# A change to a kernel

A Trainium2 kernel in raw Bass. Each change is traced through the code before it is run; then its result is given, and at the end why.

## The inputs

From the reference program:

~~~python
D_MODEL = 1024
BATCH = 1
SEQ = 128
DEPTH = 2
DEC_BATCH = 1
DEC_SEQ = 512
PAST_LEN = 128
GRID_W = 64
N_HEADS = 8
HEAD_K = 128
HEAD_V = 128
HK = N_HEADS * HEAD_K
HV = N_HEADS * HEAD_V
QKV_W = 2 * HK + HV
N_PROJ = QKV_W + HV + 4 * N_HEADS
CONV_K = 5
CHUNK = 64
POOL_WINDOWS = (2, 4, 8, 16)
N_POOL_GROUPS = 4
GC = D_MODEL // N_POOL_GROUPS
D_FF = 2816
N_EXPERTS = 8
TOP_K = 2
D_FF_E = 1408
N_DN = (DEPTH + 1) // 2
N_POOL = DEPTH // 2
N_DENSE = (DEPTH + 1) // 2
N_MOE = DEPTH // 2
ALPHA = (2.0 * DEPTH) ** 0.25
BETA_INIT = (8.0 * DEPTH) ** -0.25
EPS = 1e-6
kernel_name = 'hybrid_deltanet_pool_dit_step'
_drawn_inputs = setup_inputs
def setup_inputs(seed: int = 0) -> dict:
    key = jax.random.key(seed)
    ks = jax.random.split(key, 32)
    f32 = jnp.float32
    def nrm(k, shape, s):
        return jax.random.normal(k, shape, f32) * s
    dt = jnp.exp(jax.random.uniform(ks[12], (N_DN, 2, N_HEADS), f32, math.log(1e-3), math.log(1e-1)))
    return {
        'x_prompt': nrm(ks[0], (BATCH, SEQ, D_MODEL), 1.0),
        'x_sample': nrm(ks[1], (DEC_BATCH, DEC_SEQ, D_MODEL), 1.0),
        'state_dn': nrm(ks[2], (DEC_BATCH, N_DN, 2, N_HEADS, HEAD_K, HEAD_V), 0.1),
        'c': nrm(ks[3], (DEC_BATCH, D_MODEL), 1.0),
        'c_ctx': nrm(ks[4], (D_MODEL,), 1.0),
        'ada_w': nrm(ks[5], (DEPTH, D_MODEL, 6 * D_MODEL), 0.5 * D_MODEL ** -0.5),
        'ada_b': nrm(ks[6], (DEPTH, 6 * D_MODEL), 0.02),
        'ln_g': 1.0 + nrm(ks[7], (DEPTH, 2, D_MODEL), 0.02),
        'ln_b': nrm(ks[8], (DEPTH, 2, D_MODEL), 0.02),
        'dn_w_in': nrm(ks[9], (N_DN, D_MODEL, N_PROJ), D_MODEL ** -0.5),
        'dn_conv': nrm(ks[10], (N_DN, CONV_K, QKV_W), CONV_K ** -0.5),
        'dn_a_log': jnp.log(jax.random.uniform(ks[11], (N_DN, 2, N_HEADS), f32, 1.0, 16.0)),
        'dn_dt_bias': dt + jnp.log(-jnp.expm1(-dt)),
        'dn_norm_g': 1.0 + nrm(ks[13], (N_DN, HEAD_V), 0.02),
        'dn_w_out': nrm(ks[14], (N_DN, HV, D_MODEL), HV ** -0.5 * BETA_INIT),
        'pool_w': nrm(ks[15], (N_POOL, N_POOL_GROUPS, GC, GC), GC ** -0.5 * BETA_INIT),
        'pool_b': nrm(ks[16], (N_POOL, D_MODEL), 0.02),
        'pool_scale': 1.0 + nrm(ks[17], (N_POOL, D_MODEL), 0.02),
        'ffn_w_gu': nrm(ks[18], (N_DENSE, D_MODEL, 2 * D_FF), D_MODEL ** -0.5),
        'ffn_w_down': nrm(ks[19], (N_DENSE, D_FF, D_MODEL), D_FF ** -0.5 * BETA_INIT),
        'moe_router': nrm(ks[20], (N_MOE, D_MODEL, N_EXPERTS), D_MODEL ** -0.5),
        'moe_w_gu': nrm(ks[21], (N_MOE, N_EXPERTS, D_MODEL, 2 * D_FF_E), D_MODEL ** -0.5),
        'moe_w_down': nrm(ks[22], (N_MOE, N_EXPERTS, D_FF_E, D_MODEL), D_FF_E ** -0.5 * BETA_INIT),
    }
def setup_inputs(seed=0):
    import zlib
    import numpy as np
    out = dict(_drawn_inputs(seed))
    spreads = {}
    factors = {'state_dn': 8.0, 'dn_norm_g': 8.0, 'pool_b': 8.0, 'pool_scale': 8.0}
    for name, (base, spread) in spreads.items():
        noise = np.random.default_rng([zlib.crc32(name.encode()), seed]).standard_normal(out[name].shape)
        drawn = base * np.exp(spread * noise) if base else spread * noise
        out[name] = __import__('jax').numpy.asarray(drawn.astype(out[name].dtype))
    for name, factor in factors.items():
        out[name] = (out[name] * factor).astype(out[name].dtype)
    return out
~~~

## The kernel

This version passes the check below. Parts that the changes do not touch are left out, as marked.

~~~python
from contextlib import ExitStack
import numpy as np
import concourse.bass as bass
from concourse import mybir
F32 = mybir.dt.float32
F32R = mybir.dt.float32r
I32 = mybir.dt.int32
U32 = mybir.dt.uint32
ALU = mybir.AluOpType
ACT = mybir.ActivationFunctionType
AX = mybir.AxisListType
P = 128
D = 1024
KD = D // P
T = 5
NT = T * P
H = 8
# ... lines 18 to 20 left out
WINDOWS = (2, 4, 8, 16)
ALPHA = (2.0 * 2) ** 0.25
EPS = 1e-6
RING = 3
# ... lines 25 to 32 left out
ORDER = (1, 0, 2, 3)
PROJ = (5, 7)
UNITS = 8
# ... lines 36 to 39 left out
IDENT, LT, ONES = range(3)
POOL = 3
N_CONST = POOL + 2 * len(WINDOWS)
LE, GE, GT = range(N_CONST, N_CONST + 3)
LEVEL = GT + 1
HB = P // 2
IDC = LEVEL + LEVELS - 1
N_ALL = IDC + 1
def shape_constants():
# ... lines 49 to 65 left out
    for kind, seg in enumerate((P, GRID_W)):
        for g, w in enumerate(WINDOWS):
            for t in range(P):
                base = t // seg * seg
                lo, hi = max(t - w // 2, base), min(t - w // 2 + w, base + seg)
# ... lines 71 to 73 left out
class Ring:
    def __init__(self):
        self.base = 0
    def slot(self, k):
        return (self.base + k) % RING
    def loaded(self, k, i=0, per=0):
        return 32 * ((self.base + k) // RING + 1) + i * (32 * (per // RING))
# ... lines 81 to 95 left out
def backbone(nc, A, out_prompt, out_sample, out_state, mod_dram, xs_dram, ys_dram, xpark, combo_dram):
    with ExitStack() as ctx:
        def sb(name, shape, dt=F32):
            return ctx.enter_context(nc.sbuf_tensor(name, shape, dt))
        def sem(name):
            return ctx.enter_context(nc.semaphore(name))
        ctx_all = ctx
        ctx = ExitStack()
# ... lines 104 to 108 left out
        ctx = ctx_all
        cm = sb("cm", [P, N_CONST, P])
        x = sb("x", [P, T, D])
        ctx = ExitStack()
        wring_lo = sb("wring_lo", [P, RING, 4, 512], F32R)
        ctx.close()
# ... lines 115 to 121 stand in the diff
        wab = sb("wab", [P, KD, 32])
        rw = sb("rw", [P, KD, 8])
        dtb = sb("dtb", [P, 16])
        alog = sb("alog", [P, 16])
        ngcol = sb("ngcol", [P, 1])
        gates5 = sb("gates5", [P, 12, T, 16])
        ss = sb("ss", [P, 8, T])
        mhalf = sb("mhalf", [P, T])
        lnst = sb("lnst", [P, T, 2, 6])
        lnmv = sb("lnmv", [P, T, 2])
        rstd = sb("rstd", [P, 2, T])
        ln0_raw = sb("ln0_raw", [P, 6, KD])
        ln0_combo = sb("ln0_combo", [P, 4, KD])
        ctx = ExitStack()
        late_mod = sb("late_mod", [P, 2, 512])
        ctx.close()
        ctx = ctx_all
        rt = sb("rt", [P, 12, T, 8])
        before = sb("before", [P, 3, T, 12])
# ... lines 141 to 146 left out
        zeros = sb("zeros", [P, 256])
        ctx = ExitStack()
        cmd = sb("cmd", [P, N_ALL - N_CONST, P])
# ... lines 150 to 152 left out
        xh = sb("xh", [P, KD, NT], F32R)
        xl = sb("xl", [P, KD, NT], F32R)
        cv = sb("cv", [P, 4, 644])
        big = sb("big", [P, H * NT + 2 * NT])
# ... lines 157 to 162 stand in the diff
        sb("below_span_low", [P, 3864])
        span_low = sb("span_low", [P, 2, NT], F32R)
# ... lines 165 to 167 left out
        ctx = ExitStack()
# ... lines 169 to 177 left out
        ctx = ExitStack()
# ... lines 179 to 183 left out
        ctx = ExitStack()
# ... lines 185 to 202 left out
        ctx = ExitStack()
# ... lines 204 to 213 left out
        ctx = ctx_all
        xs_stage = x
        def carve(buf, off, n, **dims):
            ap = buf[:, off:off + n]
            if not dims:
                return ap
# ... lines 220 to 225 stand in the diff
        offd = carve(spare, 0, 2 * NC, d=2, t=NC)
        vt = carve(spare, 640, 2 * NC, d=2, t=NC)
        inv = carve(spare, 1280, 2 * NC, d=2, t=NC)
# ... lines 229 to 237 left out
        xT = carve(scratch, 1944, KD * NT, k=KD, t=NT)
# ... lines 239 to 260 left out
        def mod_acc(g):
            return oT[:, MOD_HOME[g], 0:512] if g < 4 else late_mod[:, g - 4, :]
# ... lines 263 to 266 left out
        def chunk_hi(q):
            return odd_chunk_hi if q % 2 else even_chunk_hi
        def chunk_of(buf, q):
            return buf[:, (KD + q) % RING, 0:2, :].rearrange("p a (b n) -> p (a b) n", n=P)
# ... lines 271 to 274 left out
        PP = [ctx.enter_context(nc.psum_tensor(f"pp{i}", [P, 1024], F32)) for i in range(4)]
        def bank(i):
            return PP[i // 2][:, 512 * (i % 2):512 * (i % 2) + 512]
        names = """consts_in x_in small_in once_ps cond_ready ada_ps ada_sb bias_in mod_out mod_zero
# ... lines 279 to 282 left out
            s_upd sp_ready state_in state_out sqo_done sso_done rno_step og_step ogT_ps oT_ready res_ps res_step
            ln_step ln_rstd poolT_ps poolT_sb pool_ps route_step route_act final_out pool_const
# ... lines 285 to 291 stand in the diff
        F = [{n: sem(f"{n}{l}") for n in ("gu_ps", "sil_done", "h_done", "hT_ps", "hTh_ready", "hTl_ready",
                                          "down_ps", "half_done", "y_copied", "y_out", "xs_in", "xsT_ps",
                                          "xTh_ready", "xTl_ready") if l or n not in ("xs_in", "y_out")} for l in range(2)]
        slot_split = [sem(f"slot_split_{half}") for half in ("first", "second")]
# ... lines 296 to 304 left out
        ident = cm[:, IDENT, :]
# ... lines 306 to 316 left out
        AB0, SPA, SPB, G_, BETA, EG, EK, EL, EKB, TMP, MINUS_EG, T2 = range(12)
        LB, G_LOW = AB0, T2
# ... lines 319 to 341 left out
        def _(sp):
            ring = Ring()
# ... lines 344 to 349 stand in the diff
                if n:
                    return [(dst[:, 0:n, :], src[:, 0:n, :]), (dst[:, n:2 * n, :], src[:, n:2 * n, :])]
                return [(dst[:, :, 0:w], src[:, :, 0:w]), (dst[:, :, w:2 * w], src[:, :, w:2 * w])]
            def fill(k, parts, i=0, per=0, l=None):
                if l is None:
                    sp.wait_ge(S["slot_free"], ring.freed(k, i, per))
                if l == 0 and i == 0 and k < RING:
                    sp.wait_ge(S["slot_free"], ring.freed(k))
                elif l and isinstance(i, int) and i == 0 and 0 < k < RING:
                    sp.wait_ge(S["slot_free"], 2 * (ring_of[0].base + k) + 2 * RING)
                for half, pieces in enumerate(parts(ring.slot(k))):
                    if l is not None:
# ... lines 362 to 384 stand in the diff
                    dst = chunk_of(wring, q)
                    return [quarters(dst[:, 4 * a:4 * a + 4, :], A["dn_w_in"][hd + KD * c][:, 4 * a:4 * a + 4, :])
                            for a in range(2)]
                fill(q, parts)
            def ada_loads(lo, hi):
                for i in range(lo, hi):
                    layer, c0 = MOD_GROUPS[1 + i // 16]
                    k, half = i // 2 % KD, i % 2
                    if i >= RING:
                        sp.wait_ge(S["ada_ps"], 1 + (i - RING) // 2 + 1)
                    sp.dma_start(ada_buf(i), A["ada_w"][layer][k * P:(k + 1) * P, c0 + 1024 * half:c0 + 1024 * half + 1024]
                                 .rearrange("p (b n) -> p b n", b=2)).then_inc(ada_in[i % RING], 16)
            out_ring = Ring()
            out_ring.base = KD + CHUNKS * H
            def out_load(k, half, n, h):
                s = out_ring.slot(k)
                for dst, src in quarters(wring[:, s, 2 * half:2 * half + 2, :],
                                         A["dn_w_out"][0].rearrange("(k p) n -> p k n", p=P)[:, h:h + 2, 512 * n:512 * n + 512]):
                    sp.dma_start(dst, src).then_inc(slot_loaded[s][half], 16)
            def out_skip(k, half):
# ... lines 405 to 412 stand in the diff
            for hd in range(H):
                for b, ahead in enumerate((2, 3, None, 4, 5)):
                    i = 2 * (BURSTS * hd + b) + RING
# ... lines 416 to 419 left out
                    elif ahead and q < CHUNKS * H + RING:
                        k = q - CHUNKS * H
                        sp.wait_ge(S["slot_free"], 2 * (KD + CHUNKS * H + k + 1))
                        out_load(k, 0, 0, 2 * k)
            sp.wait_ge(S["ada_ps"], 1 + BURSTS * H)
# ... lines 425 to 445 left out
            def expert_fill(l, e, k, gu_w, down_w):
                if k < 12:
                    j, a = k // 2, k % 2
                    w = 512 if j < 5 else 256
                    def parts(s):
                        src = [gu_w[4 * j + 2 * a + b] if j < 5 else gu_w[20 + a][:, 512 * b:512 * b + 512] for b in range(2)]
# ... lines 452 to 533 left out
            for k in range(2):
                for split in slot_split:
                    sp.wait_ge(split, k + 1 + 18 * 8 + 36)
                for half in slot_loaded[ring.slot(k)]:
                    sp.sem_inc(half, 32)
# ... lines 539 to 547 left out
        def _(pe):
            ring = Ring()
            pe.sem_inc(S["slot_free"], 2 * RING)
            def slot(k, i=0, per=0):
                for half in slot_loaded[ring.slot(k)]:
# ... lines 553 to 597 stand in the diff
                return slice(HB * t, HB * t + HB)
# ... lines 599 to 602 left out
            def project(h, lo, hi):
                for i in range(lo, hi):
                    pos, k = i // UNITS, i % UNITS
                    b0, b1 = proj_banks(h, pos)
                    q = CHUNKS * h + pos
                    if k == 0:
                        if pos == 0:
                            pe.wait_ge(S["chunk_low_pool"], h + 1)
                        else:
                            pe.wait_ge(S["chunk_low_dve"], 3 * h + pos)
                        if pos == 0 and h:
                            pe.wait_ge(S["ex_ready"], 2 * h)
# ... lines 615 to 621 stand in the diff
                                           start=(k == 0 and n == 0), stop=(k == KD - 1 and n == 2))
                            if k == 0 and (pos or h == 1) and n == 0 and side == 0:
                                mm.then_inc(S["slot_free"], 2)
                    if k == KD - 1:
                        mm.then_inc(S["q_k_v_ps"], 1)
            def mod_burst(b):
                k, out = b % KD, bank(1 + 2 * (b % 2))
                for i in (2 * b, 2 * b + 1):
                    pe.wait_ge(ada_in[i % RING], 16 * (i // RING + 1))
                if b >= 2:
                    pe.wait_ge(S["ada_sb"], b)
# ... lines 633 to 865 left out
            def scan(h):
# ... lines 867 to 911 left out
                solve(h, 4)
# ... lines 913 to 920 stand in the diff
            for kind, (mf, mb) in enumerate(((LE, GE), (GT, LT), (ONES, ONES))):
                pe.matmul(cum[:, kind, :, 0:8], cmat(mf), gf, start=True, stop=True)
                mm = pe.matmul(cum[:, kind, :, 8:16], cmat(mb), gb, start=True, stop=True)
            mm.then_inc(S["once_ps"], 1)
# ... lines 925 to 962 left out
            pe.sem_inc(S["slot_free"], 4)
# ... lines 964 to 975 left out
            pe.sem_inc(S["slot_free"], 4)
# ... lines 977 to 1175 left out
            pe.sem_inc(S["slot_free"], 4)
# ... lines 1177 to 1211 left out
        def _(pool):
# ... lines 1213 to 1264 left out
            def k_decayed(h, d):
# ... lines 1266 to 1268 left out
                elif d == 0:
                    pool.wait_ge(S["gate_step"], 12)
                pool.tensor_tensor(per_tile(kdec(d)), per_tile(kn), col_bc(gcol(EKB, d, h)), ALU.mult)\
# ... lines 1272 to 1278 stand in the diff
            gate_masks(0)
            k_scale(0)
            chunk_low(CHUNKS)
# ... lines 1282 to 1324 left out
            for i in range(T):
                ins = pool.memset(marks[:, :, i], P * i + 0.5 if i else -0.5)
# ... lines 1327 to 1377 left out
        def _(act):
# ... lines 1379 to 1383 left out
            act.sem_inc(F[1]["y_out"], 1)
            act.wait_ge(S["once_ps"], 1)
            act.wait_ge(S["mod_zero"], 2)
            act.activation(cs[:, :, 0:2], PP[3][:, 0:16].rearrange("p (r k) -> p k r", r=2), ACT.Silu)\
                .then_inc(S["cond_ready"], 1)
            def load_bias(g):
                layer, c0 = MOD_GROUPS[g]
                for r in range(2):
                    act.dma_start(mod_rows(g, r), A["ada_b"][layer][c0:c0 + 2048].rearrange("(j n) -> j n", n=512))\
                        .then_inc(S["bias_in"], 16)
            def store_mod(g):
                layer, c0 = MOD_GROUPS[g]
                act.wait_ge(S["ada_sb"], 1 + last_burst(g))
                for r in range(2):
# ... lines 1398 to 1440 stand in the diff
                    act.wait_ge(S["conv_step"], 15 * (h - 1) + 5 * (pos + 1))
                else:
                    act.wait_ge(S["pool_const"], 2)
# ... lines 1444 to 1447 left out
                act.activation(cbuf[:, c, 6 + HALF:6 + NT], bank(b1)[:, 0:HALF], ACT.Copy).then_inc(S["conv_in"], 1)
            def z_silu(h, side):
# ... lines 1450 to 1455 left out
                src = bank(3) if h else bank(side)
# ... lines 1457 to 1547 left out
            def scan(h):
# ... lines 1549 to 1588 left out
                if h + 2 < H:
                    chunk_high(CHUNKS * (h + 2) + 1)
# ... lines 1591 to 1601 stand in the diff
            k_squares(0)
            conv_silu(0, 1)
            act.wait_ge(S["gate_step"], 11)
# ... lines 1605 to 1763 left out
            for t in range(T):
# ... lines 1765 to 1767 left out
                act.activation(pT[:, t % 2, :], PP[t % 2][:, :], ACT.Copy).then_inc(S["poolT_sb"], 1)
            def first_high(k, s):
                act.wait_ge(slot_loaded[ring_of[1].slot(k)][s], ring_of[1].loaded(k))
# ... lines 1771 to 1774 left out
            for t in range(T):
                if t == 3:
                    first_high(1, 0)
                    first_high(1, 1)
# ... lines 1779 to 1789 stand in the diff
            ffn(1)
# ... lines 1791 to 1796 left out
            for t in range(T):
                for i in range(2):
                    act.activation(gate_diag[:, t, i, :], ident, ACT.Copy, scale=gates2[:, i, t:t + 1]).then_inc(S["end_act"], 1)
            for t in range(T):
                square_sum(t)
        @block.vector
# ... lines 1803 to 1855 stand in the diff
            bc16 = lambda a: a.rearrange("p (o h) -> p o h", o=1).to_broadcast([P, T, 16])
            gstep(dve.tensor_tensor(gates5[:, T2, :, :], abv[:, :, 0:16], bc16(dtb[:, :]), ALU.add))
            gstep(dve.scalar_tensor_tensor(gates5[:, SPA, :, :], gates5[:, T2, :, :], -1.0, gates5[:, T2, :, :], ALU.mult, ALU.max))
            dve.wait_ge(S["gate_act"], 4)
# ... lines 1860 to 1866 left out
            dve.wait_ge(S["gate_act"], 5)
            gstep(dve.tensor_scalar(gates5[:, LB, :, :], gates5[:, LB, :, :], -1.0, None, ALU.mult))
            def conv(h, pos, lo, hi):
                c = ORDER[pos]
                a = cv_of(c, h)
                for j in range(lo, hi):
                    wcol = convw[:, j, h + 8 * c:h + 8 * c + 1]
                    if j == 0:
# ... lines 1875 to 1880 left out
                        ins = dve.tensor_scalar(a, cbuf[:, c, 0:644], wcol, None, ALU.mult)
                    else:
                        dve.wait_ge(S["conv_step"], 15 * h + (5 * pos + j))
                        ins = dve.scalar_tensor_tensor(a, cbuf[:, c, j:j + 644], wcol, a, ALU.mult, ALU.add)
# ... lines 1885 to 2024 left out
            def scan(h):
# ... lines 2026 to 2097 left out
                if nx:
                    a_blocks(h + 1, 1)
# ... lines 2100 to 2108 stand in the diff
            dve.wait_ge(S["gate_act"], 6)
            gstep(dve.tensor_tensor(gates5[:, EKB, :, :], gates5[:, BETA, :, :], gates5[:, EK, :, :], ALU.mult))
            gstep(dve.tensor_scalar(gates5[:, MINUS_EG, :, :], gates5[:, EG, :, :], -1.0, None, ALU.mult))
# ... lines 2112 to 2119 left out
            res_n = [0]
            def rstep(ins):
# ... lines 2122 to 2128 stand in the diff
                dve.wait_ge(S["res_ps"], T * n + t + 1)
                v = rstep(dve.tensor_tensor(tmp, bank(out_bank(n, t)), g1_rows[1 if t else 0][:, cols], ALU.mult))
# ... lines 2131 to 2133 left out
                dve.bn_stats(lnst[:, t, n, :], x[:, t, cols]).then_inc(S["ln_step"], 1)
            def h_row(t):
# ... lines 2136 to 2141 left out
                dve.scalar_tensor_tensor(h, x[:, t, :], lnmv[:, t, 0:1], sc2[:, r, :], ALU.subtract, ALU.mult).then_inc(S["h_tiles"], 1)
# ... lines 2143 to 2151 left out
            def add_y(e, a, t):
                b = t if a == 0 or t > 1 else 5 + t
                i = (2 * e + a) * T + t
                cols = slice(512 * a, 512 * a + 512)
# ... lines 2156 to 2328 left out
                dve.scalar_tensor_tensor(xt, xt, lnmv[:, t, 0:1], ag_row, ALU.subtract, ALU.mult).then_inc(S["x2_step"], 1)
                dve.wait_ge(S["x2_step"], 2 * t + 1)
                dve.wait_ge(S["pool_ps"], t + 1)
                dve.scalar_tensor_tensor(xt, xt, rstd[:, 1, t:t + 1], PP[2 + t % 2][:, :], ALU.mult, ALU.add).then_inc(S["x2_step"], 1)
# ... lines 2333 to 2362 left out
            def rts(ins):
                step[0] += 1
                ins.then_inc(S["route_step"], 1)
# ... lines 2366 to 2368 left out
            c8 = lambda a: a.to_broadcast([P, T, 8])
            w8 = slice(4, 12)
            for k in range(2):
# ... lines 2372 to 2378 stand in the diff
            rts(dve.tensor_tensor(rt[:, E_, :, :], lg, c8(rt[:, SUM, :, 0:1]), ALU.subtract))
            dve.wait_ge(S["route_act"], 1)
# ... lines 2381 to 2384 left out
            dve.wait_ge(S["pool_const"], 4)
# ... lines 2386 to 2402 left out
            rts(dve.tensor_tensor(rt[:, SEL, :, :], rt[:, TOP, :, :], rt[:, SECOND, :, :], ALU.add))
            rsync()
# ... lines 2405 to 2411 stand in the diff
            over = flat[:, 320:360].rearrange("p (e i) -> p e i", e=8)
# ... lines 2413 to 2463 left out
                dve.scalar_tensor_tensor(xt, xt, lnmv[:, t, 0:1], norm_row(0), ALU.subtract, ALU.mult).then_inc(S["x2_step"], 1)
                dve.wait_ge(S["x2_step"], 2 * T + 2 * t + 1)
                dve.scalar_tensor_tensor(xt, xt, rstd[:, 1, t:t + 1], norm_row(1), ALU.mult, ALU.add).then_inc(S["x2_step"], 1)
# ... lines 2467 to 2496 left out
_INS = ["x_prompt", "x_sample", "state_dn", "c", "c_ctx", "ada_w", "ada_b", "ln_g", "ln_b", "dn_w_in", "dn_conv",
        "dn_a_log", "dn_dt_bias", "dn_norm_g", "dn_w_out", "pool_w", "pool_b", "pool_scale", "ffn_w_gu",
        "ffn_w_down", "moe_router", "moe_w_gu", "moe_w_down"]
def kernel(**inputs):
    import numpy as _np
    import concourse.bacc as _bacc
    from concourse.bass_utils import run_bass_kernel_spmd as _run
# ... lines 2504 to 2516 stand in the diff
    A["consts"] = nc.dram_tensor("in_consts", arrays["in_consts"].shape, F32, kind="ExternalInput").ap()
    outs = [nc.dram_tensor(n, s, F32, kind="ExternalOutput").ap()
            for n, s in (("y_prompt", (1, P, D)), ("y_sample", (1, 4 * P, D)), ("new_state", (1, 1, 2, H, P, P)))]
    scratch = [nc.dram_tensor(n, s, F32, kind="Internal").ap()
# ... lines 2521 to 2525 left out
~~~

## The check

Each version is built for the chip and then run in the instruction-level simulator with its race detector on. The run must end, and the outputs must be finite and agree with the reference within bounds. A version can fail by a data race, a semaphore race, a deadlock, NaN or inf, wrong values, a read of memory that it has not written, or a refusal by the build. The simulator fills memory that was never written with NaN and refuses most reads of bytes that still belong to an earlier tile.

## Change 1, to the kernel above

~~~diff
--- before.py
+++ after.py
@@ -115,7 +115,7 @@
         ctx = ctx_all
         wring = sb("wring", [P, RING, 4, 512])
         modcol = sb("modcol", [P, 2, 2, KD])
-        condr = sb("condr", [16, P])
+        condr = sb("condr", [32, P])
         cs = sb("cs", [P, KD, 32])
         convr = sb("convr", [120, P])
         convw = sb("convw", [P, 5, 24])
@@ -157,6 +157,10 @@
         scratch = sb("scratch", [P, 15388])
         strict_mask = sb("strict_mask", [P, 2, P], F32R)
         g_high = sb("g_high", [P, T, 16], F32R)
+        ctx.close()
+        ctx = ExitStack()
+        sb("below_first_low", [P, (N_ALL - N_CONST) * P + 6 * P + 2 * KD * NT + 4 * 644])
+        first_low = sb("first_low", [P, KD, P], F32R)
         ctx.close()
         ctx = ExitStack()
         sb("below_scratch", [P, (N_ALL - N_CONST) * P + 6 * P + 2 * KD * NT + 4 * 644 + H * NT + 2 * NT])
@@ -220,6 +224,10 @@
             names = " ".join(dims)
             return ap.rearrange(f"p ({names}) -> p {names}", **dims)
         oT = carve(big, 0, H * NT, h=H, t=NT)
+        first_chunk = carve(big, 0, KD * P, k=KD, c=P)
+        first_rows_sb = carve(big, 2 * NT, 512, i=2, c=256)
+        pick_rows = rstd[:, 0, 0:2]
+        first_bias = lnst.rearrange("p t a b -> p (t a b)")[:, 0:2 * KD].rearrange("p (w k) -> p w k", w=2)
         kn, rhs = carve(big, H * NT, NT), carve(big, H * NT + NT, 2 * P, d=2, t=P)
         NC = T * HB
         spare = x[:, :, :].rearrange("p t d -> p (t d)")
@@ -285,7 +293,7 @@
             xt_upper xs_zero slot_hi hrow_ready xs_scattered x_parked x_back hcol_ps hcol_ready tbl_ready y_in
             end_rows end_act end_res end_out g1_in ln0_rows_in g2_in ln0_in h_tiles
             ln0_x ffn_res ksum raw_in combo_step mid_rows_in gs_in pool_bias_in h2_rows_in
-            a2_in pw_scaled x2_step """.split()
+            a2_in pw_scaled x2_step first_ps first_sb """.split()
         S = {n: sem(n) for n in names}
         slot_loaded = [[sem(f"slot_loaded{i}_{half}") for half in ("first", "second")] for i in range(RING)]
         ada_in = [sem(f"ada_in{i}") for i in range(RING)]
@@ -344,6 +352,7 @@
             sp.dma_start(cm[:, 0:POOL, :], A["consts"][:, 0:POOL, :]).then_inc(S["consts_in"], 16)
             sp.dma_start(condr[0:8, :], A["c_ctx"].rearrange("(k p) -> k p", p=P)).then_inc(S["small_in"], 16)
             sp.dma_start(condr[8:16, :], A["c"][0].rearrange("(k p) -> k p", p=P)).then_inc(S["small_in"], 16)
+            sp.dma_start(condr[16:32, :], A["ada_b"][0][0:2 * D].rearrange("(k p) -> k p", p=P)).then_inc(S["small_in"], 16)
             sp.dma_start(convr[:, :], A["dn_conv"][0].rearrange("j (c p) -> (j c) p", p=P)).then_inc(S["small_in"], 16)
             def quarters(dst, src):
                 n, w = dst.shape[1] // 2, dst.shape[2] // 2
@@ -362,23 +371,18 @@
                         sp.wait_ge(slot_split[half], k + 1 + i * per + 36 * l)
                     for dst, src in pieces:
                         sp.dma_start(dst, src).then_inc(slot_loaded[ring.slot(k)][half], 16)
-            def rows2048(k):
+            def first_columns(k):
                 def parts(s):
-                    return [quarters(wring[:, s, 2 * a:2 * a + 2, :],
-                                     A["ada_w"][0][k * P:(k + 1) * P, 1024 * a:1024 * a + 1024].rearrange("p (b n) -> p b n", b=2))
-                            for a in range(2)]
+                    src = A["ada_first"][k].rearrange("p (a n) -> p a n", a=4)
+                    return [quarters(wring[:, s, 2 * a:2 * a + 2, :], src[:, 2 * a:2 * a + 2, :]) for a in range(2)]
                 return parts
             sp.dma_start(x[:, 0, :], A["x_prompt"][0]).then_inc(S["x_in"], 16)
             sp.dma_start(x[:, 1:T, :], A["x_sample"][0].rearrange("(t p) d -> p t d", p=P)).then_inc(S["x_in"], 16)
+            sp.dma_start(first_chunk, A["dn_w_in"][KD * ORDER[0]]).then_inc(S["x_in"], 16)
+            sp.dma_start(wab[:, :, :], A["dn_w_ab"]).then_inc(S["x_in"], 16)
             for k in range(KD):
-                fill(k, rows2048(k))
+                fill(k, first_columns(k))
             ring.base += KD
-            sp.dma_start(cmd[:, :, :], A["consts"][:, N_CONST:, :]).then_inc(S["consts_in"], 16)
-            sp.dma_start(wab[:, :, :], A["dn_w_ab"]).then_inc(S["small_in"], 16)
-            sp.dma_start(rw[:, :, :], A["moe_router"][0].rearrange("(k p) n -> p k n", p=P)).then_inc(S["small_in"], 16)
-            sp.dma_start(dtb[:, :], A["dn_dt_bias"][0].rearrange("d h -> (d h)").partition_broadcast(P)).then_inc(S["small_in"], 16)
-            sp.dma_start(alog[:, :], A["dn_a_log"][0].rearrange("d h -> (d h)").partition_broadcast(P)).then_inc(S["small_in"], 16)
-            sp.dma_start(ngcol[:, :], A["dn_norm_g"][0].rearrange("(p o) -> p o", o=1)).then_inc(S["small_in"], 16)
             def chunk_fill(q):
                 hd, c = q // CHUNKS, ORDER[q % CHUNKS]
                 def parts(s):
@@ -405,8 +409,13 @@
                 s = out_ring.slot(k)
                 sp.wait_ge(slot_loaded[s][half], out_ring.loaded(k - RING))
                 sp.sem_inc(slot_loaded[s][half], 32)
-            for q in range(RING):
-                chunk_fill(q)
+            chunk_fill(1)
+            sp.dma_start(cmd[:, :, :], A["consts"][:, N_CONST:, :]).then_inc(S["consts_in"], 16)
+            sp.dma_start(rw[:, :, :], A["moe_router"][0].rearrange("(k p) n -> p k n", p=P)).then_inc(S["small_in"], 16)
+            sp.dma_start(dtb[:, :], A["dn_dt_bias"][0].rearrange("d h -> (d h)").partition_broadcast(P)).then_inc(S["small_in"], 16)
+            sp.dma_start(alog[:, :], A["dn_a_log"][0].rearrange("d h -> (d h)").partition_broadcast(P)).then_inc(S["small_in"], 16)
+            sp.dma_start(ngcol[:, :], A["dn_norm_g"][0].rearrange("(p o) -> p o", o=1)).then_inc(S["small_in"], 16)
+            chunk_fill(2)
             ada_loads(0, RING)
             for q in range(RING, 2 + CHUNKS):
                 chunk_fill(q)
@@ -553,45 +562,46 @@
                     pe.wait_ge(half, ring.loaded(k, i, per))
                 return ring.slot(k)
             pe.wait_ge(S["consts_in"], 16)
-            pe.wait_ge(S["small_in"], 48)
-            pe.transpose(PP[3][:, 0:16], condr[:, :], ident[0:16, 0:16]).then_inc(S["once_ps"], 1)
+            pe.wait_ge(S["small_in"], 64)
+            pe.transpose(PP[3][:, 0:32], condr[:, :], ident[0:32, 0:32]).then_inc(S["once_ps"], 1)
             pe.transpose(PP[3][:, 512:632], convr[:, :], ident[0:120, 0:120]).then_inc(S["once_ps"], 1)
-            def transpose_x(lo, hi):
-                for t in range(lo, hi):
-                    if t >= 4:
-                        pe.wait_ge(S["xt_ready"], t - 3)
-                        pe.wait_ge(S["xt_upper"], t - 3)
-                    for k in range(KD):
-                        mm = pe.transpose(PP[t % 4][:, k * P:(k + 1) * P], x[:, t, k * P:(k + 1) * P], ident)
-                    mm.then_inc(S["xt_ps"], 1)
-            pe.wait_ge(S["x_in"], 32)
-            transpose_x(0, 3)
-            pe.wait_ge(S["cond_ready"], 1)
-            for k in range(KD):
-                s = slot(k)
-                for j in range(4):
-                    mm = pe.matmul(bank(6)[32 * j:32 * j + 32, :], cs[:, k, :], wring[:, s, j, :],
-                                   start=(k == 0), stop=(k == KD - 1))
-                mm.then_inc(S["slot_free" if k < KD - 1 else "ada_ps"], 2 if k < KD - 1 else 1)
-            pe.wait_ge(S["ada_ps"], 1)
-            pe.sem_inc(S["slot_free"], 2)
-            ring.base += KD
-            pe.wait_ge(S["mod_zero"], 1)
-            pe.wait_ge(S["ada_sb"], 1)
-            for c in range(4):
-                mm = pe.transpose(bank(7)[:, c * P:(c + 1) * P], mod_acc(0)[:, c * P:(c + 1) * P], ident)
-            mm.then_inc(S["once_ps"], 1)
-            pe.wait_ge(S["modcol_ready"], 1)
-            transpose_x(3, T)
-            pe.wait_ge(S["consts_in"], 32)
-            pe.wait_ge(S["small_in"], 16 * 8)
+            pe.wait_ge(S["x_in"], 64)
             for t in range(T):
-                pe.wait_ge(S["xt_ready"], max(t + 1, 2))
-                pe.wait_ge(S["xt_upper"], max(t + 1, 2))
+                if t >= 2:
+                    pe.wait_ge(S["xt_ready"], t - 1)
+                    pe.wait_ge(S["xt_upper"], t - 1)
                 for k in range(KD):
+                    mm = pe.transpose(PP[t % 2][:, k * P:(k + 1) * P], x[:, t, k * P:(k + 1) * P], ident)
+                mm.then_inc(S["xt_ps"], 1)
+            def first_strips(c):
+                w = wring[:, ring.slot(c), :, :].rearrange("p a (b n) -> p (a b) n", n=256)
+                if c >= 2:
+                    pe.wait_ge(S["first_sb"], c - 1)
+                for i in range(2):
+                    pe.wait_ge(slot_loaded[ring.slot(c)][i], ring.loaded(c))
+                    for j in range(4):
+                        mm = pe.matmul(bank(4)[32 * j:32 * j + 32, 256 * (c % 2):256 * (c % 2) + 256], cs[:, 4 * i + j, :],
+                                       w[:, 4 * i + j, :], start=(i == 0), stop=(i == 1))
+                mm.then_inc(S["first_ps"], 1)
+            def first_columns(c):
+                pe.wait_ge(S["first_sb"], c + 1)
+                pe.sem_inc(S["slot_free"], 2)
+                for w in range(2):
+                    mm = pe.matmul(bank(6)[:, 64 + 4 * c + 2 * w:66 + 4 * c + 2 * w], first_rows_sb[:, c % 2, w * P:(w + 1) * P],
+                                   pick_rows, start=True, stop=True)
+                mm.then_inc(S["once_ps"], 1)
+            def gate_columns(k):
+                if k == 0:
+                    pe.wait_ge(S["xt_ready"], T)
+                    pe.wait_ge(S["xt_upper"], T)
+                    pe.wait_ge(S["pool_const"], 3)
+                    pe.matmul(bank(2)[:, 0:32 * T], ident, zeros[:, 0:32 * T], start=True, stop=False)
+                pe.wait_ge(S["xt_upper"], T + k + 1)
+                for t in range(T):
                     mm = pe.matmul(bank(2)[:, 32 * t:32 * t + 32], xT[:, k, t * P:(t + 1) * P], wab[:, k, :],
-                                   start=(k == 0), stop=(k == KD - 1))
-            mm.then_inc(S["once_ps"], 2)
+                                   start=False, stop=(k == KD - 1))
+                if k == KD - 1:
+                    mm.then_inc(S["once_ps"], 1)
             def tiles(j):
                 return slice(j * P, (j + 1) * P)
             def blk(t):
@@ -615,7 +625,9 @@
                             pe.wait_ge(S["v_ready"], h)
                         elif pos:
                             pe.wait_ge(S["conv_in"], 3 * h + pos)
-                    hi, lo = chunk_hi(q)[:, k, :], chunk_of(wring_lo, q)[:, k, :]
+                    if q == 0:
+                        pe.wait_ge(S["xl_ready"], k + 1)
+                    hi, lo = chunk_hi(q)[:, k, :], chunk_of(wring_lo, q)[:, k, :] if q else first_low[:, k, :]
                     for n, (w, xs) in enumerate(((hi, xh), (hi, xl), (lo, xh))):
                         for side, b in enumerate((b0, b1)):
                             mm = pe.matmul(bank(b)[:, 0:HALF], w, xs[:, k, HALF * side:HALF * (side + 1)],
@@ -913,8 +925,25 @@
                 early(11, 12)
                 z_side(h + 1, 1, 6, 8)
                 adds(h, 4)
-            pe.wait_ge(S["xl_ready"], T)
-            project(0, 0, 3 * UNITS)
+            pe.wait_ge(S["cond_ready"], 1)
+            pe.wait_ge(S["mod_zero"], 3)
+            for c in range(KD):
+                first_strips(c)
+                if c == 5:
+                    for half in slot_loaded[ring.slot(c)]:
+                        pe.sem_inc(half, 32)
+                if c >= 2:
+                    project(0, c - 2, c - 1)
+                first_columns(c)
+                if c == KD - 1:
+                    pe.sem_inc(S["ada_ps"], 1)
+                if c >= 2:
+                    gate_columns(c - 2)
+            ring.base += KD
+            for k in range(KD - 2, KD):
+                project(0, k, k + 1)
+                gate_columns(k)
+            project(0, UNITS, 3 * UNITS)
             pe.wait_ge(S["gate_step"], 6)
             gf, gb = gates5[:, G_, :, 0:8], gates5[:, G_, :, 8:16]
             cum = bank(6)[:, 0:240].rearrange("p (s t h) -> p s t h", s=3, h=16)
@@ -1272,7 +1301,8 @@
                     .then_inc(S["kdec_ready"], 1)
             def chunk_low(q):
                 pool.wait_ge(S["chunk_high"], q + 1)
-                pool.tensor_tensor(chunk_of(wring_lo, q), chunk_of(wring, q), chunk_hi(q)[:, :, :].bitcast(F32), ALU.subtract)\
+                low, whole = (chunk_of(wring_lo, q), chunk_of(wring, q)) if q else (first_low[:, :, :], first_chunk)
+                pool.tensor_tensor(low, whole, chunk_hi(q)[:, :, :].bitcast(F32), ALU.subtract)\
                     .then_inc(S["chunk_low_pool"], 1)
             chunk_low(0)
             pool.wait_ge(S["gate_step"], 10)
@@ -1398,43 +1428,37 @@
                     act.dma_start(mod_dram[layer, r, c0:c0 + 2048].rearrange("(j n) -> j n", n=512), mod_rows(g, r))\
                         .then_inc(S["mod_out"], 16)
             act.wait_ge(S["mod_zero"], 3)
-            for g in range(6):
+            for g in range(1, 6):
                 load_bias(g)
-            def x_high(t):
-                act.wait_ge(S["xt_ready"], t + 1)
-                act.wait_ge(S["xt_upper"], t + 1)
-                act.activation(xh[:, :, t * P:(t + 1) * P], xT[:, :, t * P:(t + 1) * P], ACT.Copy).then_inc(S["xh_ready"], 1)
             def chunk_high(q):
                 s, n = (KD + q) % RING, (KD + q) // RING + 1
-                for half in slot_loaded[s]:
-                    act.wait_ge(half, 32 * n)
+                if q:
+                    for half in slot_loaded[s]:
+                        act.wait_ge(half, 32 * n)
+                else:
+                    act.wait_ge(S["x_in"], 64)
                 if q >= 2:
                     act.wait_ge(S["slot_free"], 2 * RING + 2 * (KD + q - 1))
-                act.activation(chunk_hi(q)[:, :, :], chunk_of(wring, q), ACT.Copy).then_inc(S["chunk_high"], 1)
-            act.wait_ge(S["modcol_ready"], 1)
+                act.activation(chunk_hi(q)[:, :, :], chunk_of(wring, q) if q else first_chunk, ACT.Copy).then_inc(S["chunk_high"], 1)
             for t in range(T):
-                r = 1 if t else 0
                 act.wait_ge(S["xt_ps"], t + 1)
-                for k in range(KD // 2, KD):
-                    ins = act.activation(xT[:, k, t * P:(t + 1) * P], PP[t % 4][:, k * P:(k + 1) * P], ACT.Identity,
+                act.activation(xT[:, KD // 2:KD, t * P:(t + 1) * P], PP[t % 2][:, 512:1024].rearrange("p (k t) -> p k t", t=P),
+                               ACT.Copy).then_inc(S["xt_upper"], 1)
+            chunk_high(0)
+            act.wait_ge(S["xt_ready"], T)
+            act.wait_ge(S["xt_upper"], T)
+            for k in range(KD):
+                act.wait_ge(S["modcol_ready"], k + 1)
+                for r, cols in enumerate((slice(0, P), slice(P, NT))):
+                    ins = act.activation(xT[:, k, cols], xT[:, k, cols], ACT.Identity,
                                          scale=modcol[:, 1, r, k:k + 1], bias=modcol[:, 0, r, k:k + 1])
                 ins.then_inc(S["xt_upper"], 1)
-                if t:
-                    x_high(t - 1)
-            x_high(T - 1)
-            chunk_high(0)
+                act.wait_ge(S["xt_upper"], T + k + 1)
+                act.activation(xh[:, k, :], xT[:, k, :], ACT.Copy).then_inc(S["xh_ready"], 1)
             chunk_high(1)
             act.wait_ge(S["consts_in"], 32)
             for i, m in enumerate((LT, GT)):
                 act.activation(strict_mask[:, i, :], cmat(m), ACT.Copy)
-            act.wait_ge(S["gate_step"], 3)
-            act.activation(gates5[:, SPA, :, :], gates5[:, SPA, :, :], ACT.Exp, scale=-1.0).then_inc(S["gate_act"], 1)
-            act.activation(gates5[:, TMP, :, :], gates5[:, AB0, :, :], ACT.Exp, scale=-1.0).then_inc(S["gate_act"], 1)
-            act.activation(alog[:, :], alog[:, :], ACT.Exp).then_inc(S["gate_act"], 1)
-            act.wait_ge(S["gate_act"], 1)
-            act.activation(gates5[:, SPB, :, :], gates5[:, SPA, :, :], ACT.Ln, bias=1.0).then_inc(S["gate_act"], 1)
-            act.wait_ge(S["gate_step"], 7)
-            act.activation(gates5[:, LB, :, :], gates5[:, TMP, :, :], ACT.Ln).then_inc(S["gate_act"], 1)
             def conv_input(h, pos):
                 act.wait_ge(S["q_k_v_ps"], CHUNKS * h + pos + 1)
                 if h:
@@ -1591,11 +1615,19 @@
                 out_square(h)
             conv_input(0, 0)
             chunk_high(2)
+            act.wait_ge(S["gate_step"], 3)
+            act.activation(gates5[:, SPA, :, :], gates5[:, SPA, :, :], ACT.Exp, scale=-1.0).then_inc(S["gate_act"], 1)
+            act.activation(gates5[:, TMP, :, :], gates5[:, AB0, :, :], ACT.Exp, scale=-1.0).then_inc(S["gate_act"], 1)
+            act.activation(alog[:, :], alog[:, :], ACT.Exp).then_inc(S["gate_act"], 1)
+            act.wait_ge(S["gate_act"], 1)
+            act.activation(gates5[:, SPB, :, :], gates5[:, SPA, :, :], ACT.Ln, bias=1.0).then_inc(S["gate_act"], 1)
+            act.wait_ge(S["gate_step"], 7)
+            act.activation(gates5[:, LB, :, :], gates5[:, TMP, :, :], ACT.Ln).then_inc(S["gate_act"], 1)
             conv_input(0, 1)
             chunk_high(3)
             conv_silu(0, 0)
             conv_input(0, 2)
-            act.wait_ge(S["once_ps"], 6)
+            act.wait_ge(S["once_ps"], 12)
             cum = bank(6)[:, 0:240].rearrange("p (s q) -> p s q", s=3)
             act.activation(gates5[:, EG:EG + 3, :, :].rearrange("p s t h -> p s (t h)"), cum, ACT.Exp)\
                 .then_inc(S["gate_act"], 1)
@@ -1779,11 +1811,11 @@
                 act.wait_ge(S["hcol_ps"], t + 1)
                 act.activation(hcol[:, :, t * P:(t + 1) * P], PP[t % 2][:, :].rearrange("p (k t) -> p k t", k=KD), ACT.Copy)\
                     .then_inc(S["hcol_ready"], 1)
-            act.wait_ge(S["once_ps"], 6 + T - 1)
+            act.wait_ge(S["once_ps"], 12 + T - 1)
             act.activation(lgT[:, 0:512], PP[3][0:8, 0:512], ACT.Copy).then_inc(S["hcol_ready"], 1)
             act.wait_ge(S["hcol_ps"], T + 1)
             act.activation(iota, bank(4)[:, 0:P], ACT.Copy).then_inc(S["hcol_ready"], 1)
-            act.wait_ge(S["once_ps"], 6 + T)
+            act.wait_ge(S["once_ps"], 12 + T)
             act.activation(lgT[:, 512:NT], PP[3][0:8, 512:NT], ACT.Copy).then_inc(S["hcol_ready"], 1)
             act.wait_ge(S["route_step"], 2)
             act.activation(rt[:, 0, :, :], rt[:, 0, :, :], ACT.Exp).then_inc(S["route_act"], 1)
@@ -1803,53 +1835,52 @@
         def _(dve):
             dve.wait_ge(S["once_ps"], 2)
             dve.tensor_copy(convw[:, :, :].rearrange("p j c -> p (j c)"), PP[3][:, 512:632]).then_inc(S["mod_zero"], 1)
+            dve.memset(cs[:, :, :], 0.0).then_inc(S["mod_zero"], 1)
+            for w in range(2):
+                dve.tensor_scalar(first_bias[:, w, :], PP[3][:, 16 + KD * w:16 + KD * w + KD], float(w), None, ALU.add)
+            dve.tensor_reduce(pick_rows, ident.rearrange("p (s r) -> p r s", s=4)[:, 0:2, :], AX.X, ALU.add)
+            dve.memset(late_mod[:, :, :], 0.0)
+            dve.memset(oT[:, 5:8, 0:512], 0.0).then_inc(S["mod_zero"], 1)
             dve.memset(xinv[:, :, :, :], 0.0)
-            dve.memset(cs[:, :, :], 0.0).then_inc(S["mod_zero"], 1)
-            dve.memset(late_mod[:, :, :], 0.0)
-            dve.memset(oT[:, 3:8, 0:512], 0.0).then_inc(S["mod_zero"], 1)
             for l in range(2):
                 for n in ("hTl_ready", "xTl_ready"):
                     dve.sem_inc(F[l][n], 1)
             dve.sem_inc(slot_split[0], RING)
             def add_mod(b, out):
                 dve.wait_ge(S["ada_ps"], b + 1)
-                g = 0 if b == 0 else 1 + (b - 1) // KD
-                dve.wait_ge(S["bias_in"], 32 * 6)
-                if b:
-                    dve.wait_ge(S["ada_sb"], b)
+                g = 1 + (b - 1) // KD
+                dve.wait_ge(S["bias_in"], 32 * 5)
+                dve.wait_ge(S["ada_sb"], b)
                 dve.tensor_tensor(mod_acc(g), mod_acc(g), out, ALU.add).then_inc(S["ada_sb"], 1)
+            for t in range(T):
+                dve.wait_ge(S["xt_ps"], t + 1)
+                dve.tensor_copy(xT[:, 0:KD // 2, t * P:(t + 1) * P], PP[t % 2][:, 0:512].rearrange("p (k t) -> p k t", t=P))\
+                    .then_inc(S["xt_ready"], 1)
             dve.wait_ge(S["mod_zero"], 3)
-            add_mod(0, bank(6))
-            dve.wait_ge(S["once_ps"], 3)
-            mc = bank(7).rearrange("p (c j q) -> p q j c", c=4, q=32)
-            for w in range(2):
-                for r in range(2):
-                    ins = dve.tensor_scalar(modcol[:, w, r, :].rearrange("p (j c) -> p j c", j=2), mc[:, r, 2 * w:2 * w + 2, :],
-                                            float(w), None, ALU.add)
-            ins.then_inc(S["modcol_ready"], 1)
-            dve.wait_ge(S["modcol_ready"], 1)
-            for t in range(T):
-                r = 1 if t else 0
-                dve.wait_ge(S["xt_ps"], t + 1)
-                for k in range(KD // 2):
-                    last = dve.tensor_scalar(xT[:, k, t * P:(t + 1) * P], PP[t % 4][:, k * P:(k + 1) * P],
-                                             modcol[:, 1, r, k:k + 1], modcol[:, 0, r, k:k + 1], ALU.mult, ALU.add)
-                last.then_inc(S["xt_ready"], 1)
+            dve.sem_inc(S["ada_sb"], 1)
+            def x_low(k):
+                dve.wait_ge(S["xh_ready"], k + 1)
+                dve.tensor_tensor(xl[:, k, :], xT[:, k, :], xh[:, k, :].bitcast(F32), ALU.subtract).then_inc(S["xl_ready"], 1)
+            for c in range(KD):
+                dve.wait_ge(S["first_ps"], c + 1)
+                dve.tensor_copy(first_rows_sb[:, c % 2, :], bank(4)[:, 256 * (c % 2):256 * (c % 2) + 256]).then_inc(S["first_sb"], 1)
+                dve.wait_ge(S["once_ps"], 2 + c + 1)
+                dve.tensor_tensor(modcol[:, :, :, c], bank(6)[:, 64 + 4 * c:68 + 4 * c].rearrange("p (w r) -> p w r", w=2),
+                                  first_bias[:, :, c:c + 1].to_broadcast([P, 2, 2]), ALU.add).then_inc(S["modcol_ready"], 1)
+                if c:
+                    x_low(c - 1)
+            x_low(KD - 1)
             def chunk_low(q):
                 dve.wait_ge(S["chunk_high"], q + 1)
                 dve.tensor_tensor(chunk_of(wring_lo, q), chunk_of(wring, q), chunk_hi(q)[:, :, :].bitcast(F32), ALU.subtract)\
                     .then_inc(S["chunk_low_dve"], 1)
-            for t in range(T):
-                cols = slice(t * P, (t + 1) * P)
-                dve.wait_ge(S["xh_ready"], t + 1)
-                dve.tensor_tensor(xl[:, :, cols], xT[:, :, cols], xh[:, :, cols].bitcast(F32), ALU.subtract).then_inc(S["xl_ready"], 1)
             chunk_low(1)
             step = [0]
             def gstep(ins):
                 step[0] += 1
                 ins.then_inc(S["gate_step"], 1)
                 dve.wait_ge(S["gate_step"], step[0])
-            dve.wait_ge(S["once_ps"], 5)
+            dve.wait_ge(S["once_ps"], 11)
             abv = bank(2)[:, 0:160].rearrange("p (t w) -> p t w", t=T)
             gstep(dve.tensor_copy(gates5[:, AB0, :, :], abv[:, :, 16:32]))
             dve.wait_ge(S["small_in"], 16 * 8)
@@ -2100,9 +2131,10 @@
                 right_sides(4)
                 outputs(4)
                 assert done[0] == 18
+            chunk_low(2)
             for part in range(2):
                 conv(0, part, 0, 5)
-                chunk_low(part + 2)
+            chunk_low(3)
             k_sums(0)
             k_normal(0)
             conv(0, 2, 0, 5)
@@ -2122,7 +2154,7 @@
                 res_n[0] += 1
                 ins.then_inc(S["res_step"], 1)
                 return res_n[0]
-            dve.wait_ge(S["x_in"], 64)
+            dve.wait_ge(S["x_in"], 96)
             def residual0(n, t):
                 cols = slice(512 * n, 512 * n + 512)
                 tmp = res1 if t % 2 else res0
@@ -2372,7 +2404,7 @@
                 dve.wait_ge(S["slot_hi"], hi_count(1, 2 * k))
                 dve.tensor_tensor(wlo[:, 2 * k, :, :], wring[:, ring_of[1].slot(k), 0:2, :],
                                   whi[:, 2 * k, :, :].bitcast(F32), ALU.subtract).then_inc(slot_split[0], 1)
-            dve.wait_ge(S["once_ps"], 7 + T)
+            dve.wait_ge(S["once_ps"], 13 + T)
             lg = bank(5)[:, 0:40].rearrange("p (t e) -> p t e", t=T)
             rts(dve.tensor_reduce(rt[:, SUM, :, 0:1], lg, AX.X, ALU.max))
             rsync()
@@ -2405,7 +2437,7 @@
             assert step[0] <= ROUTE_SEL, step[0]
             dve.sem_inc(S["route_step"], ROUTE_SEL - step[0])
             step[0] = ROUTE_SEL
-            dve.wait_ge(S["once_ps"], 8 + T)
+            dve.wait_ge(S["once_ps"], 14 + T)
             dve.wait_ge(S["pool_const"], 4)
             rank = bank(5)[:, 0:40].rearrange("p (t e) -> p t e", t=T)
             upto = tiles_before[:, 2, 4:4 + T, :]
@@ -2504,13 +2536,14 @@
     nc = _bacc.Bacc("TRN2", target_bir_lowering=False, num_devices=1)
     arrays, A = {}, {}
     laid = {name: _np.asarray(inputs[name]) for name in _INS}
+    laid["ada_first"] = laid["ada_w"][0][:, 0:2 * D].reshape(KD, P, 2, KD, P).transpose(3, 1, 0, 2, 4).reshape(KD, P, 2 * D)
     w_in = laid["dn_w_in"][0].reshape(KD, P, -1)
     laid["dn_w_in"] = w_in[:, :, 0:4 * D].reshape(KD, P, 4 * KD, P).transpose(2, 1, 0, 3)
     laid["dn_w_ab"] = w_in[:, :, 4 * D:].transpose(1, 0, 2)
     ffn_gu = laid["ffn_w_gu"][0].reshape(D, 2, 2, FE).transpose(2, 0, 1, 3)
     laid["ffn_w_gu"], laid["ffn_w_down"] = by_slots(ffn_gu, laid["ffn_w_down"][0].reshape(2, FE, D))
     laid["moe_w_gu"], laid["moe_w_down"] = by_slots(laid["moe_w_gu"][0], laid["moe_w_down"][0])
-    for name in _INS + ["dn_w_ab"]:
+    for name in _INS + ["dn_w_ab", "ada_first"]:
         arrays[f"in_{name}"] = _np.ascontiguousarray(laid[name])
         A[name] = nc.dram_tensor(f"in_{name}", arrays[f"in_{name}"].shape, F32, kind="ExternalInput").ap()
     arrays["in_consts"] = shape_constants()
~~~

### Trace

1. Hunks in order.
 - `condr` grows to 32 rows.
 - `first_low` (F32R) is allocated beneath `scratch`.
 - `first_chunk`, `first_rows_sb`, `pick_rows`, `first_bias` become views of `big`, `rstd`, `lnst`. Semaphores `first_ps`, `first_sb` are added.
 - SP: `ada_b` rows go into `condr`; chunk 0 and `wab` load on `x_in`; `ada_first` fills replace `rows2048`; constants load after `chunk_fill(1)`.
 - PE: 32-column transpose, x transposes into `PP[t % 2]`, strips in bank 4, columns in bank 6, gates in bank 2, `project(0, ...)` interleaved.
 - Pool: `chunk_low(0)` writes `first_low`.
 - ACT: plain copies of xT, per-k modulation, gate exponentials moved later.
 - DVE: bias, pick, copies, `modcol`, `x_low`; `chunk_low(2)` moves.
 - Constants of `once_ps`, `x_in`, `bias_in` change. The host lays out `ada_first`.

2. Addresses. `below_first_low` holds cmd, 6·P, xh, xl and cv. `below_scratch` is the same sum plus `H * NT + 2 * NT`, the size of `big`, so `first_low` starts at `big`, exactly where `first_chunk` lies. Does the alias destroy data? `pool.tensor_tensor(low, whole, ...)` runs in place at equal element addresses, after `chunk_high` 1, so ACT has already read the chunk. `first_rows_sb` covers elements 1280..1791 (head 2); the bias rows are zeroed in heads 5..7. No overlap appears. `MOD_HOME` is left out, so the narrowing of the memset from `3:8` to `5:8` cannot be checked.

3. Weight layout. `transpose(3, 1, 0, 2, 4)` gives (c, p, k, w, n), so column k·256 + w·128 + n. A slot of 4×512 viewed in 256s has index k. Half i of the loads covers a = 2i, 2i+1, that is k = 4i..4i+3, matching `w[:, 4 * i + j, :]` behind `slot_loaded[...][i]`. Each half gets two pieces of 16, giving 32 per load as `loaded` expects.

4. Strip arithmetic. Partition 32j + r of bank 4 sums k = j and 4 + j. `ident.rearrange("p (s r) -> p r s", s=4)[:, 0:2, :]` reduced over s is 1 where p mod 32 = r. The second matmul therefore sums the four strips into columns 64 + 4c + 2w + r. `modcol[:, :, :, c]` reads (w r) and adds bias w, with 1.0 for w = 1. `condr` rows 16 + 8w + k land at PSUM columns 16 + 8w + k. The values agree.

5. PSUM flags. In bank 4 the two halves share a zero region: `start` at c+1 clears bits, but the earlier half is already summed. By the Trainium skill page on PSUM, `first_mm` clears bits, not data. In bank 2 one opening matmul writes zeros to all 160 columns and the later ones use `start=False`, so five tile groups do not clear one another. `zeros` is guarded by `pool_const` 3, whose increment is left out.

6. Bank timing, PE against DVE. Strips(c+1) follow `first_columns(c)`, which waits `first_sb` c+1, so DVE has copied strip c. Column matmuls(c+1) wait `first_sb` c+2, incremented after DVE's modcol read of c in its strict queue. `first_rows_sb` slot c%2 is rewritten only after DVE waited `once_ps` 2+c, past matmul c-2. Transposes at t = 2 wait `xt_ready` 1 and `xt_upper` 1; the DVE half and the ACT half of each PP lie in different banks. `proj_banks` is left out.

7. Bank 6, ACT against DVE. ACT reads `PP[3][:, 0:16]` for Silu after `mod_zero` 2. DVE, right after the memset that raises it to 2, reads `PP[3][:, 16 + KD * w:...]`, the same bank. Nothing orders these two reads. The PSUM page counts reads against reads by two engines as a collision on the chip. The columns are disjoint and neither is a write, so no data depends on their order; a detector of conflicting accesses needs a write, unless it models bank timing. This stays as the main open risk. PE's next writes in bank 6 wait `cond_ready` 1 and `mod_zero` 3, which cover both reads.

8. Counts. `small_in`: four loads before PE's wait of 64; rw, dtb, alog, ngcol bring 128. The fifth issues only after slot releases that follow PE's wait. `x_in`: four loads make 64, and the old later 32 gives 96. `once_ps`: 2 + 8 + 1 = 11, cum makes 12; later constants each gain six. `bias_in`: 5 groups × 2 × 16 = 160. `ada_ps` gets 1 at c = 7, `ada_sb` 1 from DVE's `sem_inc`.

9. Ring. Slot 2 held loads 2, 5 and formerly chunk 0. PE adds 32 per half after strips(5) waited 64, giving 96; chunk 3 then reaches 128, and `chunk_high(3)` expects 32·(11 // 3 + 1) = 128. Releases: eight from `first_columns`, starting from 6. Chunk 1 needs 20, seven releases; chunk 2 needs 22, eight; chunk 3 needs 24, the increment at project pos 1. Each slot's matmuls are finished before its release, since `first_sb` came from reading their results.

10. Progress. At PE c = 2, project k = 0 needs `xl_ready` 1; DVE's `x_low(0)` runs at c = 1 after modcol 1 and needs `xh_ready` 1 from ACT, which needs of the `modcol_ready` counts only 1. At c = 7, k = 5 needs `x_low(5)`, run at c = 6. The last pair, k = 6 and 7, follows all columns. `gate_columns(0)` needs `xt_upper` 6, which precedes `xh_ready` 1. No cycle arises.

11. Moved gate exponentials. ACT does conv_input(0,0), chunk_high(2), then waits `gate_step` 3. `chunk_high(2)` needs `slot_free` 24, from pos 1, which needs `chunk_low_dve` 1 and `conv_in` 1; DVE runs `chunk_low(1)` before the gates. DVE's gates need `once_ps` 11, issued before pos 1. Pos 2 needs `chunk_low(2)`, now ahead of conv and after `gate_act` 5, which ACT gives before conv_input(0,1). This closes.

12. Removed waits. PE no longer waits `consts_in` 32 before `cmat(LE)`. ACT waits it before `strict_mask`, then raises `conv_in`, on which PE waits at pos 1: ordered. PE's lost `small_in` 128 wait is carried by DVE's wait and PE's `gate_step` 6. `wab` is covered by `x_in` 64.

13. xT reuse. `q_k_v_ps` 1 comes before `gate_columns(7)`, so ACT's cbuf write can overlap that read of xT. xT begins at `scratch` 1944, and cbuf rows of 648 for three chunks would end exactly there; cbuf's carve is left out, so the spacing only suggests disjointness.

14. Same-engine hazards. DVE's `first_bias` is read after its wait `mod_zero` 3, incremented by a later op in a strict queue. ACT waits `xt_upper` T + k + 1 before making xh. `pick_rows` reaches PE behind `mod_zero` 3.

15. Weighing. No certain fault is found. The riskiest new access is the in-place `first_low` over `first_chunk`, closed by `pool.wait_ge(S["chunk_high"], q + 1)`; the unordered bank 6 reads of step 7 are the main doubt. The forecast is a pass.

Verdict before the run: it passes the check (chance of passing: 69 in 100).

### Result

The version failed with a data race.

~~~text
PsumBankConflict: PSUM bank conflict (core 0): Activation READ(pp3) and the earlier DVE READ(pp3) both use PSUM bank 6, partitions 0-31, and nothing orders them: the earlier instruction is DVE instruction #4 and engine Activation is only synchronized with DVE instructions through #2.
Prior Instruction I-19865 : DVE TensorScalarPtr out=[dt.float32@lnst_set+8:[[60, 128], [1, 8]]] in=[dt.float32@pp3_set+24:[[1024, 128], [1, 8]], 1] op0=AluOpType.add reverse0=False op1=AluOpType.bypass reverse1=False apply_transpose=False is_tensor_scalar_addr=False is_scalar_tensor_tensor=False is_tensor_tensor_scan=False negate_second_output=False 
Current Instruction I-15981 : ACT Activation wait:S[mod_zero]>=2 out=[dt.float32@cs_set:[[256, 128], [32, 8], [1, 2]]] in=[dt.float32@pp3_set:[[1024, 128], [1, 8], [8, 2]], 0, 1, 0] func=ActivationFunctionType.Silu  update:S[cond_ready]++1
~~~

## Trying a fix

Step 7 named this pair. ACT's Silu, released by `mod_zero` 2, is covered only through DVE instruction #2, the `cs` memset; the change put the `first_bias` reads behind it, #4 being w = 1. Both touch bank 6. The repair must place both reads before the increment that ACT waits for.

~~~diff
--- before.py
+++ after.py
@@ -1836,7 +1836,7 @@
             dve.wait_ge(S["once_ps"], 2)
             dve.tensor_copy(convw[:, :, :].rearrange("p j c -> p (j c)"), PP[3][:, 512:632]).then_inc(S["mod_zero"], 1)
-            dve.memset(cs[:, :, :], 0.0).then_inc(S["mod_zero"], 1)
             for w in range(2):
                 dve.tensor_scalar(first_bias[:, w, :], PP[3][:, 16 + KD * w:16 + KD * w + KD], float(w), None, ALU.add)
+            dve.memset(cs[:, :, :], 0.0).then_inc(S["mod_zero"], 1)
             dve.tensor_reduce(pick_rows, ident.rearrange("p (s r) -> p r s", s=4)[:, 0:2, :], AX.X, ALU.add)
             dve.memset(late_mod[:, :, :], 0.0)
~~~

The `cs` memset becomes DVE instruction #4 and follows both bias reads, so `mod_zero` 2 covers them before ACT reads bank 6. No count changes, and DVE waits for nothing new, so no cycle can form. `first_bias` still precedes `mod_zero` 3. The remaining risk is a second fault hidden by this early stop, mainly in `proj_banks`, `MOD_HOME` or other left-out lines; the traced counts favour a pass. Chance of passing: 72 in 100.

The patched version stopped with an error in the simulator.

~~~text
RuntimeError: I-1989: start=False matmul into pp1 outside an open accumulation group in that PSUM bank (none started, already stopped, or the data belongs to another group): missing start=True?
~~~

### A second try, on top of the first

The run shows the first fault gone: the bank 6 conflict is not reported, and a fault that it hid shows. `pp1` holds banks 2 and 3, and `gate_columns` is the printed code that changed there. Its opening matmul over `bank(2)[:, 0:32 * T]` starts one group for the bank. At k = KD - 1 the loop sets `stop` for every t, so t = 0 closes the group, and t = 1 arrives with `start=False` after it was "already stopped". The old loop gave each t its own start; the change shared the start but kept a stop per tile. Step 5 looked at starts alone. The repair needs one stop, on the last tile. A start per tile would clear the bank's bits while other tiles are still accumulating, so it is no choice.

~~~diff
--- before.py
+++ after.py
@@ -600,5 +600,5 @@
                 for t in range(T):
                     mm = pe.matmul(bank(2)[:, 32 * t:32 * t + 32], xT[:, k, t * P:(t + 1) * P], wab[:, k, :],
-                                   start=False, stop=(k == KD - 1))
+                                   start=False, stop=(k == KD - 1 and t == T - 1))
                 if k == KD - 1:
                     mm.then_inc(S["once_ps"], 1)
~~~

One start and one stop now bracket all 40 gate matmuls, and `once_ps` still rises on the last of them, so DVE reads a closed group. Sums and counts stay as they were. The doubts are whether the simulator accepts a final stop that names only 32 of the 160 columns, and whether a later race or left-out wait was hidden by this early stop. The message speaks of a group per bank, which favours a pass. Chance of passing: 76 in 100.

The patched version passed the check.

The run confirms that both messages are gone. Moving the bias reads cures the bank 6 fault; the one `stop` satisfies the check, though on trn2 a `stop` changes no sum, and the patched version was not run on a chip. Silu now waits for both bias reads, so that overlap is given up. The second try calls `gate_columns` "the printed code that changed there"; the x transposes into `PP[t % 2]` changed in `pp1` too, but they are no `start=False` matmuls. The `project` matmuls, now interleaved with the gates, take their banks from `proj_banks`, which is left out; that they are not the ones meant is borne out by the pass with the gate `stop` alone changed. The first try says that the repair "must place both reads before the increment". That is one way; a wait on DVE for `cond_ready` 1 before the two reads would order the pair too.

## Why change 1 failed

The rule for bank 6 is the PSUM page's: two engines on one bank and quadrant collide, even as reads of disjoint columns. Before the change, DVE first read bank 6 in `add_mod(0, bank(6))`, after `ada_ps` 1, which PE raised only after `cond_ready` 1.

The second fault's rule comes from the simulator: as the message puts it, a `start=False` matmul needs a group still open in its PSUM bank, so a group shared by several outputs on the same partitions, as here, takes one `stop`, on its last matmul. Before the change t was the outer loop, and each tile ran its own `start` and `stop` before the next tile began.

A chip can be harmed by the first fault: the page measured ScalarE-read with VectorE-read raising `PSUM_COLLISION`, with wrong data read, when the streams overlap. By the same page `last_mm` has no observable effect, so the early `stop` would leave the sums as they are there. This kernel on a chip: not run.

The trace in hindsight. Step 7 found the pair and the missing order, then discounted it: "a detector of conflicting accesses needs a write, unless it models bank timing". That was assumed; the PSUM page, which the step cites, counts reads against reads. Its remark that "no data depends on their order" is also false for the chip, since the page reports wrong data in colliding readers. Step 15 repeated the error by ranking this pair as a doubt and naming `first_low` the riskiest access.

Step 5 checked the `start` flags of bank 2 and what they clear, but not the `stop` flags. `stop=(k == KD - 1)` inside the loop over t was printed in the diff, beside a single opening `start=True`, and five stops against one start was the sign of the second fault.

Step 6 holds: before `first_rows_sb` is rewritten for c, the wait for `once_ps` 2 + c covers the column matmuls through c-1, which is more than the c-2 that the slot needs.

To carry over. When a change adds a PSUM read on DVE or ACT, list the other engine's reads of the same bank and 32-partition quadrant too, and require an order between each pair, even for disjoint columns. An increment on the instruction in front of the new read does not cover it. When several outputs on the same partitions come to share one `start`, count the stops as well: one, on the last matmul.
